# A change to a kernel

A Trainium2 kernel in raw Bass. Each change is traced through the code before it is run; then its result is given, and at the end why.

## The inputs

From the reference program:

~~~python
D_MODEL = 1024
BATCH = 1
SEQ = 512
DEPTH = 1
DEC_BATCH = 8
DEC_SEQ = 4
PAST_LEN = 4096
PAGE_SIZE = 128
GLA_HEADS = 4
GLA_DK = D_MODEL // 16
GLA_DV = D_MODEL // 8
GLA_QK = GLA_HEADS * GLA_DK
GLA_V = GLA_HEADS * GLA_DV
GLA_RANK = 16
GLA_TAU = 16.0
GLA_CHUNK = 64
M_HEADS = 4
M_DH = D_MODEL // 8
M_WIDTH = M_HEADS * M_DH
M_CHUNK = 64
CONV_W = 4
FORGET_BIAS = 3.0
R_WIDTH = D_MODEL // 2
R_BLOCKS = 8
R_BS = R_WIDTH // R_BLOCKS
R_C = 8.0
D_FF = 2816
FFN_CONV_W = 3
N_BRANCH = 3
EPS = 1e-6
IN_SIZES = (GLA_QK, GLA_QK, GLA_V, GLA_V, GLA_RANK,
            M_WIDTH, M_HEADS, M_HEADS, M_WIDTH,
            R_WIDTH, R_WIDTH,
            N_BRANCH * D_MODEL)
D_IN = sum(IN_SIZES)
D_BRANCH = GLA_V + M_WIDTH + R_WIDTH
kernel_name = 'hybrid_gla_mlstm_rglru_convffn_step'
~~~

The reference program's inputs, by name, type and shape:

~~~text
x_prompt: float32 [1, 512, 1024]
x_sample: float32 [8, 4, 1024]
state_gla_S: float32 [1, 8, 4, 64, 128]
state_mlstm_C: float32 [1, 8, 4, 128, 128]
state_mlstm_n: float32 [1, 8, 4, 128]
state_mlstm_m: float32 [1, 8, 4]
state_mlstm_conv: float32 [1, 8, 3, 512]
state_rglru_h: float32 [1, 8, 512]
state_rglru_conv: float32 [1, 8, 3, 512]
state_ffn_conv: float32 [1, 8, 2, 5632]
norm_mix_g: float32 [1, 1024]
w_in: float32 [1, 1024, 6680]
b_in: float32 [1, 6680]
w_gla_a2: float32 [1, 16, 256]
b_gla_a2: float32 [1, 256]
gla_norm_g: float32 [1, 512]
mlstm_conv_w: float32 [1, 4, 512]
mlstm_conv_b: float32 [1, 512]
w_mlstm_q: float32 [1, 4, 128, 128]
w_mlstm_k: float32 [1, 4, 128, 128]
w_mlstm_v: float32 [1, 4, 128, 128]
mlstm_norm_g: float32 [1, 512]
rglru_conv_w: float32 [1, 4, 512]
rglru_conv_b: float32 [1, 512]
w_rglru_r: float32 [1, 8, 64, 64]
b_rglru_r: float32 [1, 512]
w_rglru_i: float32 [1, 8, 64, 64]
b_rglru_i: float32 [1, 512]
rglru_lambda: float32 [1, 512]
w_branch: float32 [1, 1536, 1024]
w_out: float32 [1, 1024, 1024]
norm_ffn_g: float32 [1, 1024]
w_up: float32 [1, 1024, 5632]
ffn_conv_w: float32 [1, 3, 5632]
ffn_conv_b: float32 [1, 5632]
w_down: float32 [1, 2816, 1024]
norm_f_g: float32 [1024]
~~~

## The kernel

This version passes the check below. Parts that the changes do not touch are left out, as marked.

~~~python
from contextlib import ExitStack
import numpy as np
import concourse.bass as bass
from concourse import mybir
F32 = mybir.dt.float32
F32R = mybir.dt.float32r
ALU = mybir.AluOpType
ACT = mybir.ActivationFunctionType
X = mybir.AxisListType.X
P = 128
D_MODEL, SEQ, NB, LS = 1024, 512, 8, 4
TS = NB * LS
T = SEQ + TS
HT = T // 2
DK, DV, H = 64, 128, 4
RANK = 16
CHUNK = 64
NCH = SEQ // CHUNK
MCH = 128
NMC = SEQ // MCH
CW, FW = 4, 3
D_FF = 2816
NF = D_FF // P
KD = D_MODEL // P
# ... lines 25 to 33 left out
PW = CW - 1 + SEQ
SW = CW - 1 + LS
PADM = PW + NB * SW
CONVM = PADM - (CW - 1)
# ... lines 38 to 41 left out
U_SMALL, U_QKV, U_MU, U_RX, U_RY, U_GG, U_MO, U_GB = 0, 1, 9, 13, 17, 21, 25, 29
# ... lines 43 to 50 left out
P_G1, P_G2, P_GG, P_MG, P_MCW, P_MCB, P_RCW, P_RCB, P_BR, P_BI, P_LAM = 52, 60, 68, 72, 76, 92, 96, 112, 116, 120, 124
P_FW, P_FB, P_A2 = 128, 128 + 3 * 2 * NF, 128 + 4 * 2 * NF
PAR_N = P_A2 + 2
# ... lines 54 to 63 left out
def layer(nc, io):
    ctx = ExitStack()
    with ctx:
        sems = {}
        def s(name):
            if name not in sems:
                sems[name] = ctx.enter_context(nc.semaphore("s_" + name))
            return sems[name]
        BASE = 16512
        def at(name, shape, off, dt=F32):
            return nc.alloc_sbuf_tensor_at(name, shape, dt, offset=BASE + off)
# ... lines 75 to 78 left out
        RB = up32(553 * 4)
# ... lines 80 to 88 left out
        par = at("par", [P, PAR_N], o + 1024)
        cst = at("cst", [P, 8], o + 2272)
        o += 2304
        gv = at("gv", [P, H, T], o)
# ... lines 93 to 105 left out
        qk = at("qk", [P, 4, T], o)
        qz = at("qz", [P, 2, 2, T], o + 4 * TB)
# ... lines 108 to 113 stand in the diff
        gst = at("gst", [P, 2, P], o + 6 * TB + 2048)
        ogh = at("ogh", [P, H, T], o, F32R)
# ... lines 116 to 118 left out
        rx = at("rx", [P, 4, PADM], o)
        orh = at("orh", [P, 4, PADM], o, F32R)
        o += RXB
        ry = at("ry", [P, 4, T], o)
        orl = at("orl", [P, 4, T], o, F32R)
        ml = at("ml", [P, KD, T], o - RXB, F32R)
        o += 4 * TB
        pm = at("pm", [P, 4, PADM], o)
        xs2 = at("xs2", [TS, D_MODEL], o)
        o += RXB
        w0 = o
# ... lines 130 to 137 left out
        xp2 = at("xp2", [P, 4, D_MODEL], w0 + 8 * TB)
        rows = [at(f"row{i}", [4, 553], w0 + i * RB) for i in range(9)]
        rowf, lf, ra, rl0, ri0, rm, rF, rmm, rr = rows
        rowi = at("rowi", [4, T], w0 + 9 * RB)
        big = at("big", [P, T], w0 + 10 * RB)
# ... lines 143 to 149 stand in the diff
        junk = at("junk", [P, D_MODEL], m0_)
        gvt = at("gvt", [CHUNK, H, DV], m0_)
        ket = at("ket", [CHUNK, 2, P], m0_ + 2048)
        gat = at("gat", [CHUNK, H, CHUNK], m0_ + 3072)
        ot = at("ot", [CHUNK, H, DV], m0_ + 4096)
# ... lines 155 to 165 left out
        bd = at("bd", [P, 2, 4, P], o + 11552)
        ch = at("ch", [P, NB, P], o + 11552)
        cols = at("cols", [P, 5, 100], o + 15648)
        ecol = at("ecol", [P, 5, 68], o + 17664)
        rowb = at("rowb", [4, T], o + 19040)
# ... lines 171 to 178 stand in the diff
        dcb = sml[:, 32:80]
        nt = sml[:, 80:112]
        c4 = sml[:, 112:116]
        mstat = sml[:, 116:126]
        h0t = sml[:, 128:160]
        gsum, grs = sml[:, 160:164], sml[:, 164:168]
        mden, mrec, msum, mrs = (sml[:, 168 + 4 * i:172 + 4 * i] for i in range(4))
        lz, lz2, lp = (sml[:, 184 + 4 * i:188 + 4 * i] for i in range(3))
# ... lines 187 to 205 left out
        fstat = at("fstat", [P, 10], f2 + 6016 + 2 * TB)
        assert BASE + f2 + 6016 + 2 * TB + 64 <= 229368
# ... lines 208 to 217 stand in the diff
        def halves(i):
            return pair(i).rearrange("p (a b) -> p a b", a=2)[:, :, 0:HT]
        def split(ap):
            return ap.rearrange("p (a b) -> p a b", a=2)
        def bank(i):
            return ps[:, i * 512:(i + 1) * 512]
        def sam(ap, width=SW):
            return ap.rearrange("p (b w) -> p b w", w=width)
# ... lines 226 to 230 left out
        def prompt_cols(k):
            return slice(CHUNK * k, CHUNK * (k + 1)) if k < NCH else slice(SEQ, T)
        def mcols(c):
            return slice(MCH * c, MCH * (c + 1)) if c < NMC else slice(SEQ, T)
        visits = {}
# ... lines 236 to 265 stand in the diff
        @block.sync
        def _(sp):
# ... lines 268 to 273 left out
            def load(slot, src, kt):
                sp.dma_start(stage[:, slot, 0:kt], src).then_inc(s(f"stage{slot}"), 16)
# ... lines 276 to 300 left out
            for n, name in enumerate(("w_rglru_r", "w_rglru_i")):
                for r in range(2):
                    src = io[name][0].rearrange("(t r) d e -> r d t e", r=2)[r]
# ... lines 304 to 306 left out
            for n in range(3):
                gates = tiles(w_in, C_GATE + GATE_OF[n] * D_MODEL, KD)
                rows_ = BRANCH_ROWS[n]
                outs = w_branch[rows_:rows_ + 512, :].rearrange("(k p) (m c) -> m p k c", p=P, c=P)
                u0 = U_GB + KD * n
                def pair_of_units(i):
                    for r in range(2):
                        slot = (u0 + r) % 2
# ... lines 315 to 351 left out
        def _(pool):
            done = [0]
            def then(ins):
                done[0] += 1
                ins.then_inc(s("pool_step"), 1)
                pool.wait_ge(s("pool_step"), done[0])
# ... lines 358 to 391 left out
        def _(pe):
            mm = nc.tensor.matmul
            def tr(out, in_, k):
                return nc.tensor.transpose(out, in_, ident[0:k, 0:k])
# ... lines 396 to 431 left out
            def v_a2(_):
# ... lines 433 to 440 left out
            def v_rows(_):
# ... lines 442 to 449 left out
            def v_gla(k):
# ... lines 451 to 458 left out
                if 1 <= k <= NCH + 1:
                    c = k - 1
                    n = CHUNK if c < NCH else TS
                    cs = prompt_cols(c)
# ... lines 463 to 479 left out
                if k <= NCH:
                    n = CHUNK if k < NCH else TS
                    cs = prompt_cols(k)
                    if k == 0:
                        pe.wait_ge(s("ke"), 1)
                        pe.wait_ge(s("evac"), U_MU)
                        pe.wait_ge(s("cols"), 1)
                        pe.wait_ge(s("ecol"), 1)
                    else:
                        pe.wait_ge(s("gvt"), k)
                        pe.wait_ge(s("gat"), k)
# ... lines 491 to 498 left out
                if 1 <= k <= NCH:
                    if k >= 2:
                        pe.wait_ge(s("t3_copied"), k - 1)
                    for j in range(2):
                        ins = mm(bank(7)[:, j * 256:(j + 1) * 256], ket[:, j, :], gvt[:, 2 * j:2 * j + 2, :],
                                 start=True, stop=True)
                    ins.then_inc(s("ds"), 1)
            def v_gd(h):
                pe.wait_ge(s("vb"), h + 1)
# ... lines 508 to 524 stand in the diff
                if i == 0:
                    pe.wait_ge(s("bd_in"), 64)
                    pe.wait_ge(s("ss_new"), H)
# ... lines 528 to 537 stand in the diff
                pe.wait_ge(s("or"), 4)
                pe.wait_ge(s("rg_copied"), 4)
                for i in range(4):
                    ins = tr(bank(4)[0:9, i * P:(i + 1) * P], rhn[:, i, :], P)
                ins.then_inc(s("state_tr"), 1)
            def v_mqk(_):
                pe.wait_ge(s("wq_in"), 48)
                pe.wait_ge(s("state_rows"), 3)
# ... lines 546 to 554 left out
            def v_mA(c):
                n = MCH if c < NMC else TS
                cs = mcols(c)
# ... lines 558 to 560 left out
                else:
                    pe.wait_ge(s("mC"), c)
# ... lines 563 to 573 left out
            def v_mB(c):
# ... lines 575 to 599 left out
            def v_sH(h):
                pe.wait_ge(s(f"ch_in{h}"), 16)
                if h == 0:
                    pe.wait_ge(s("mkv"), NMC + 1)
                    pe.wait_ge(s("pt"), NMC + 1)
# ... lines 605 to 609 left out
            def v_sI(h):
# ... lines 611 to 620 left out
                ins.then_inc(s("sI"), 1)
            def v_mout(_):
                pe.wait_ge(s("ch_new"), H)
                pe.wait_ge(s("m3_copied"), NMC + 1)
                for h in range(H):
                    tr(bank(4)[:, h * P:(h + 1) * P], ct[:, h, 0:P], P)
                tr(bank(5)[0:H, 0:P], ct[:, :, P], P)
# ... lines 628 to 634 stand in the diff
                for what, k in visits.get((u, part), []):
                    parts[what](k)
            def gb_unit(n, slot, hi, lo, u, between=None):
                pe.wait_ge(s("lo"), u + 1)
                pe.wait_ge(s("gate_ev"), n)
                gemm(halves(0), slot, 0, KT_IN, x_of(xh), x_of(xl)).then_inc(s("gate_mm"), 1)
# ... lines 641 to 643 left out
                gemm(halves(1), slot, KT_IN, 4, x_of(hi), x_of(lo)).then_inc(s("gemm"), 1)
            start()
            pe.wait_ge(s("xl"), KD)
            for u in range(U_GB):
                if u >= 2:
                    pe.wait_ge(s("evac"), u - 1)
                unit(u, u % 2, u % 2, xh, xl)
                visit(u, 0)
            pe.wait_ge(s("evac"), U_GB)
# ... lines 653 to 737 left out
        def _(act):
            func = nc.scalar.activation
            done = [0]
            def then(ins):
                done[0] += 1
                ins.then_inc(s("act_step"), 1)
                act.wait_ge(s("act_step"), done[0])
            eps, one = cst[:, 0:1], cst[:, 1:2]
            outs = [0]
# ... lines 747 to 749 left out
            def hi(u):
                slot, kt = u % 2, kt_of(u)
# ... lines 752 to 759 left out
            def hi_at(k, u0, kt):
                slot = u0 % 2
# ... lines 762 to 801 left out
            def evac(u):
                src = halves(u % 2)
# ... lines 804 to 826 left out
                else:
# ... lines 828 to 831 left out
                    ins = func(split(mo[:, i, :]), src, ACT.Sigmoid, bias=par[:, PB_MO + i:PB_MO + i + 1])
                ins.then_inc(s("evac"), 1)
            a2v = ps[:, 2048:4096].rearrange("p (j a b) -> p j a b", j=2, a=2)[:, :, :, 0:HT]
            def v_a2(_):
                act.wait_ge(s("a2"), 1)
# ... lines 837 to 849 stand in the diff
            def v_rows(_):
                act.wait_ge(s("cols"), 1)
                func(dcb, bank(5)[:, P:P + 48], ACT.Exp)
                func(ecol[:, 0:4, :], cols[:, 0:4, 32:100], ACT.Exp)
# ... lines 854 to 864 stand in the diff
                    func(dec[:, 16 * j:16 * j + NCH], bc[:, j, CHUNK - 1:SEQ:CHUNK], ACT.Exp, scale=1.0 / 16)
                    ins = func(dec[:, 16 * j + NCH:16 * j + 16], bc[:, j, SEQ + LS - 1:T:LS], ACT.Exp, scale=1.0 / 16)
                ins.then_inc(s("dec"), 1)
            def v_gla(k):
                if k >= 2:
# ... lines 870 to 872 left out
                    func(gv[:, :, prompt_cols(c)], bank(7)[:, 0:H * CHUNK].rearrange("p (h t) -> p h t", h=H)[:, :, 0:n],
                         ACT.Copy).then_inc(s("t3_copied"), 1)
                if 1 <= k <= NCH + 1:
                    c = k - 1
                    n = CHUNK if c < NCH else TS
                    act.wait_ge(s("t2"), c + 1)
                    if c:
                        act.wait_ge(s("on"), c)
                    func(ot[0:n], bank(6)[0:n].rearrange("p (h d) -> p h d", h=H), ACT.Copy).then_inc(s("ot"), 1)
                if k <= NCH:
# ... lines 883 to 886 left out
                    func(ket[0:n], bank(5)[0:n, 0:2 * P].rearrange("p (j d) -> p j d", j=2), ACT.Copy).then_inc(s("ket"), 1)
                    func(gvt[0:n], bank(4)[0:n].rearrange("p (h d) -> p h d", h=H), ACT.Copy).then_inc(s("gvt"), 1)
                if 1 <= k <= NCH + 1:
# ... lines 890 to 897 stand in the diff
                        store(io["p_gla_S"][0, 0].rearrange("(j r) k v -> r k j v", r=2)[r], gst[64 * r:64 * r + 64])
            def v_cs(w):
                act.wait_ge(s("state_tr"), w + 1)
                r = (rout, rout2)[w]
                func(r[:], bank(4 + w)[0:27], ACT.Copy).then_inc(s("state_rows"), 1)
                act.wait_ge(s("state_rows"), w + 1)
                name = ("mlstm_conv", "rglru_conv")[w]
# ... lines 905 to 941 stand in the diff
                    func(mcv[:, h, 0:SEQ], acc[:, 0:SEQ], ACT.Silu)
                    func(mcv[:, h, SEQ:T].rearrange("p (b t) -> p b t", t=LS),
                         acc[:, PW:PW + NB * SW].rearrange("p (b w) -> p b w", w=SW)[:, :, 0:LS], ACT.Silu).then_inc(s("mcv"), 1)
            def v_mqk(_):
                for h in range(H):
# ... lines 947 to 949 left out
                    func(split(mq[:, h, :]), halves(2), ACT.Copy).then_inc(s("mq"), 1)
                act.dma_start(ch_buf[0][:], io["state_mlstm_C"][0].rearrange("b h v k -> h v b k")[0])\
                   .then_inc(s("ch_in0"), 16)
            def v_mA(c):
                n = MCH if c < NMC else TS
                act.wait_ge(s("mA"), c + 1)
                if c:
                    act.wait_ge(s("mU"), min(c, NMC))
                for h in range(H):
                    func(kw[0:n, h, :], bank(4)[0:n, h * P:(h + 1) * P], ACT.Copy, scale=ecol[0:n, c, 64 + h:65 + h])
                func(vt[0:n, :, 0:P], bank(5)[0:n].rearrange("p (h d) -> p h d", h=H), ACT.Copy).then_inc(s("mkv"), 1)
                act.wait_ge(s("arg"), c + 1)
                for h in range(H):
                    ins = func(arg[0:n, h, 0:n], arg[0:n, h, 0:n], ACT.Exp, bias=cols[0:n, c, h:h + 1])
# ... lines 964 to 971 stand in the diff
                n = MCH if c < NMC else TS
                act.wait_ge(s("m3"), c + 1)
                func(mq[:, :, mcols(c)], bank(6).rearrange("p (h t) -> p h t", h=H)[:, :, 0:n], ACT.Copy)\
                    .then_inc(s("m3_copied"), 1)
            def v_sH(h):
                if h == 0:
                    act.wait_ge(s("mkv"), NMC + 1)
# ... lines 979 to 984 stand in the diff
                func(cts[:, :, 0:P], ps[:, 2048:3072].rearrange("p (b k) -> p b k", b=NB), ACT.Copy).then_inc(s("cts"), 1)
            def v_sI(h):
# ... lines 987 to 996 stand in the diff
                act.wait_ge(s("state_tr"), 4)
                act.wait_ge(s("hn"), NMC + 1)
                func(arg[:], bank(4).rearrange("p (h k) -> p h k", h=H), ACT.Copy).then_inc(s("state_rows"), 1)
                func(pt[0:NB * H, 0:2, :], bank(5)[0:NB * H, 0:2 * P].rearrange("p (a k) -> p a k", a=2), ACT.Copy)\
                    .then_inc(s("state_rows"), 1)
                act.wait_ge(s("state_rows"), 5)
# ... lines 1003 to 1017 stand in the diff
                for what, k in visits.get((u, part), []):
                    parts[what](k)
            for u in range(U_GB):
# ... lines 1021 to 1024 left out
            def gate(n, col):
# ... lines 1026 to 1028 left out
                func(split(sg[:]), halves(0), ACT.Sigmoid, bias=col).then_inc(s("gate_ev"), 1)
# ... lines 1030 to 1037 left out
            def gb_mlstm(i, r, hi_next):
# ... lines 1039 to 1041 left out
                func(mh[:, bass.ds(i * 2 + r, 1), :], mix[:, bass.ds(i * 2 + r, 1), :], ACT.Copy).then_inc(s("mh"), 1)
# ... lines 1043 to 1046 left out
            for r in range(2):
                i = KD // 2 - 1
                gate(i * 2 + (2 * KD + r), par[:, PB_GATE + KD + 2 * i + r:PB_GATE + KD + 2 * i + r + 1])
# ... lines 1050 to 1055 stand in the diff
                    m = bass.ds(i * 2 + r, 1)
                    act.wait_ge(s("x1"), i * 2 + (r + 1))
# ... lines 1058 to 1061 left out
            def up_hi(j):
# ... lines 1063 to 1065 left out
                func(dst[:, SEQ:T].rearrange("p (b t) -> p b t", t=LS),
                     fsam(hp[:, FPW:PADF])[:, :, 0:LS], ACT.Copy).then_inc(s("hh"), 1)
# ... lines 1068 to 1072 left out
            func(split(rstd[:]), halves(2), ACT.Sqrt, bias=eps, scale=1.0 / D_MODEL).then_inc(s("std"), 1)
# ... lines 1074 to 1087 left out
            for g in range(6):
                n = (8 if g < 5 else 2 * NF - 40) * P
                act.wait_ge(s("fns_tr"), g + 1)
                func(fout[:, 8 * g * P:8 * g * P + n], pair(2 + g % 2)[0:2 + 2 * NB, 0:n], ACT.Copy).then_inc(s("fout"), 1)
# ... lines 1092 to 1105 left out
            act.wait_ge(s("out"), outs[0])
        @block.vector
        def _(dve):
            v = nc.vector
            done = [0]
            def then(ins):
# ... lines 1112 to 1118 stand in the diff
                                                 op0=ALU.mult, op1=ALU.add)
                    if j < taps - 1:
                        then(ins)
                return ins
# ... lines 1123 to 1126 left out
            v.memset(bd[:], 0.0).then_inc(s("cleared"), 1)
# ... lines 1128 to 1134 left out
            v.tensor_copy(par[:], bank(4)[:, 0:PAR_N]).then_inc(s("par"), 1)
# ... lines 1136 to 1142 left out
            v.tensor_copy(nt, bank(5)[:, 224:256]).then_inc(s("par"), 1)
# ... lines 1144 to 1159 left out
            def v_a2(_):
# ... lines 1161 to 1178 left out
                v.scalar_tensor_tensor(out=c4, in0=lp, scalar=8.0, in1=lz2, op0=ALU.mult, op1=ALU.add).then_inc(s("c4"), 1)
# ... lines 1180 to 1182 left out
            def v_rows(_):
# ... lines 1184 to 1213 left out
                v.tensor_tensor(rr[:, NMC:NMC + NB], last[1], before[1], ALU.add).then_inc(s("rows"), 1)
# ... lines 1215 to 1217 left out
            def v_gprep(_):
                dve.wait_ge(s("evac"), U_MU)
                dve.wait_ge(s("decays"), 1)
                for r in range(2):
                    q = slice(64 * r, 64 * r + 64)
                    v.scalar_tensor_tensor(out=qz[q, :, r, :], in0=qk[q, 0:2, :], scalar=float(DK) ** -0.5, in1=g1[q],
                                           op0=ALU.mult, op1=ALU.mult).then_inc(s("qz"), 1)
                dve.wait_ge(s("qz"), 2)
                dve.wait_ge(s("decays"), 2)
                v.tensor_tensor(kd[:], qk[:, 2:4, :], kd[:], ALU.mult)
                for j in range(2):
                    v.tensor_tensor(g1[:, j, 0:SEQ].rearrange("p (c t) -> p c t", t=CHUNK),
                                    each(bc[:, j, CHUNK - 1:SEQ:CHUNK], CHUNK),
                                    bc[:, j, 0:SEQ].rearrange("p (c t) -> p c t", t=CHUNK), ALU.subtract)
                    ins = v.tensor_tensor(g1[:, j, SEQ:T].rearrange("p (c t) -> p c t", t=LS),
                                          each(bc[:, j, SEQ + LS - 1:T:LS], LS),
                                          bc[:, j, SEQ:T].rearrange("p (c t) -> p c t", t=LS), ALU.subtract)
                ins.then_inc(s("db"), 1)
                dve.wait_ge(s("ee"), 1)
                v.tensor_tensor(qk[:, 2:4, :], qk[:, 2:4, :], g1[:], ALU.mult).then_inc(s("ke"), 1)
            def v_gla(k):
                if k <= NCH:
# ... lines 1240 to 1247 left out
                    v.tensor_tensor(gat[0:n, :, 0:n], a, mask.unsqueeze(1).broadcast_to([n, H, n]), ALU.mult)\
                        .then_inc(s("gat"), 1)
# ... lines 1250 to 1267 left out
                if 1 <= k <= NCH + 1:
                    c = k - 1
                    n = CHUNK if c < NCH else TS
                    dve.wait_ge(s("ot"), c + 1)
# ... lines 1272 to 1290 stand in the diff
                    dve.wait_ge(s("t2"), NCH + 1)
                    dve.wait_ge(s("gvt"), NCH + 1)
# ... lines 1293 to 1301 left out
            def v_gfin(_):
                dve.wait_ge(s("evac"), U_MO)
                dve.wait_ge(s("t3_copied"), NCH + 1)
                for h in range(H):
                    ins = v.scalar_tensor_tensor(out=gv[:, h, :], in0=gv[:, h, :], scalar=par[:, P_GG + h:P_GG + h + 1],
                                                 in1=gg[:, h, :], op0=ALU.mult, op1=ALU.mult)
# ... lines 1308 to 1351 stand in the diff
                v.memset(vt[:, :, P:P + 1], 1.0)
                v.memset(ct[:], 0.0).then_inc(s("ct0"), 1)
                dve.wait_ge(s("ct0"), 1)
            def v_mqk(_):
# ... lines 1356 to 1358 left out
            def v_mA(c):
                n = MCH if c < NMC else TS
                dve.wait_ge(s("mA"), c + 1)
                if c:
                    dve.wait_ge(s("mB"), c)
                mask = negm[:] if c < NMC else negs[:]
                v.tensor_tensor(arg[0:n, :, 0:n], bank(7)[0:n].rearrange("p (h t) -> p h t", h=H)[:, :, 0:n],
                                mask.unsqueeze(1).broadcast_to([n, H, n]), ALU.add).then_inc(s("arg"), 1)
# ... lines 1367 to 1369 left out
            def head_out(c, n):
# ... lines 1371 to 1373 left out
                then(v.reciprocal(mrec[0:n], mden[0:n]))
                then(v.tensor_tensor(arg[0:n], num[0:n, :, 0:P], num[0:n, :, 0:P], ALU.mult))
                then(v.tensor_reduce(msum[0:n], arg[0:n], X, ALU.add))
# ... lines 1377 to 1382 stand in the diff
                dve.wait_ge(s("mB"), c + 1)
                if c:
# ... lines 1385 to 1396 left out
            def v_mC(c):
                if c < NMC:
# ... lines 1399 to 1403 left out
                    ins.then_inc(s("mC"), 1)
                    dve.wait_ge(s("mC"), c + 1)
# ... lines 1406 to 1413 left out
            def v_sI(h):
# ... lines 1415 to 1420 left out
                dve.wait_ge(s("sI"), h + 1)
                v.tensor_tensor(nh, nh, bank(7)[:, 256:256 + NB], ALU.add)
                then(v.tensor_scalar(ti[0:TS, h, :], bank(6)[0:TS, 0:129], ecol[0:TS, NMC, h:h + 1], None, ALU.mult))
                v.tensor_tensor(num[0:TS, h, :], ti[0:TS, h, :], bank(7)[0:TS, 0:129], ALU.add).then_inc(s("snum"), 1)
                v.tensor_tensor(c_[:], c_[:], ps[:, 2048:3072].rearrange("p (b k) -> p b k", b=NB), ALU.add)\
                    .then_inc(s("ch_new"), 1)
            def v_sN(_):
                dve.wait_ge(s("snum"), H)
                dve.wait_ge(s("m3"), NMC)
                head_out(NMC, TS)
                v.nop().then_inc(s("num"), 1)
            def v_mfin(_):
                dve.wait_ge(s("evac"), U_GB)
                dve.wait_ge(s("m3_copied"), NMC + 1)
# ... lines 1435 to 1437 left out
                ins.then_inc(s("gated"), 1)
                dve.wait_ge(s("branch_hi"), 2)
                dve.wait_ge(s("mqk_mm"), 2 * H)
# ... lines 1441 to 1448 stand in the diff
                    parts[what](k)
            for u in range(U_GB):
                visit(u, 0)
            def mixed(n, u, dst, add):
# ... lines 1453 to 1459 left out
                v.tensor_tensor(dst, dst, sg[:], ALU.add).then_inc(s("br_ev"), 1)
# ... lines 1461 to 1464 left out
            with dve.Fori(0, KD // 2) as i:
                for r in range(2):
                    n = i * 2 + (2 * KD + r)
                    m = bass.ds(i * 2 + r, 1)
# ... lines 1469 to 1475 stand in the diff
            v.memset(up[:, :, 0:FW - 1], 0.0)
            v.memset(ssa[:], 0.0).then_inc(s("ssa"), 1)
            def residual(k, r):
# ... lines 1479 to 1481 left out
                v.tensor_tensor(split(x), split(x), halves(r), ALU.add).then_inc(s("x1"), 1)
                dve.wait_ge(s("x1"), k * 2 + (r + 1))
                dve.wait_ge(s("sq"), k * 2 + (r + 1))
                v.tensor_tensor(ssa[:], ssa[:], hp[:, 0:T], ALU.add).then_inc(s("ssa"), 1)
                dve.wait_ge(s("xh2"), k * 2 + (r + 1))
                g = par[:, bass.ds(k * 2 + (P_G2 + r), 1)] if not isinstance(k, int) else par[:, P_G2 + 2 * k + r:P_G2 + 2 * k + r + 1]
                v.scalar_tensor_tensor(out=xl[:, m, :].rearrange("p a t -> p (a t)"), in0=x, scalar=g,
                                       in1=xh[:, m, :].rearrange("p a t -> p (a t)").bitcast(F32),
                                       op0=ALU.mult, op1=ALU.subtract).then_inc(s("xl2"), 1)
# ... lines 1491 to 1501 left out
            def up_tile(j, r):
                f = j + NF * r
                dve.wait_ge(s("gemm"), j * 2 + (U_UP + r + 1))
                src, row = halves(r), up[:, r, :]
# ... lines 1506 to 1565 left out
def kernel(**inputs):
# ... lines 1567 to 1569 left out
    arrays, io = {}, {}
    for name, value in inputs.items():
        a = np.ascontiguousarray(value)
        arrays[name] = a
        io[name] = nc.dram_tensor(name, a.shape, mybir.dt.from_np(a.dtype), kind="ExternalInput").ap()
    for name, shape in _shapes():
        io[name] = nc.dram_tensor(name, shape, F32, kind="ExternalOutput").ap()
# ... lines 1577 to 1579 left out
~~~

## The check

Each version is built for the chip and then run in the instruction-level simulator with its race detector on. The run must end, and the outputs must be finite and agree with the reference within bounds. A version can fail by a data race, a semaphore race, a deadlock, NaN or inf, wrong values, a read of memory that it has not written, or a refusal by the build. The simulator fills memory that was never written with NaN and refuses most reads of bytes that still belong to an earlier tile.

## Change 1, to the kernel above

~~~diff
--- before.py
+++ after.py
@@ -108,6 +108,8 @@
         mix = at("mix", [P, KD, T], o)
         o += 8 * TB
         g1 = at("g1", [P, 2, T], o)
+        rout = at("rout", [27, 512], o)
+        rout2 = at("rout2", [27, 512], o + 2048)
         kd = at("kd", [P, 2, T], o + 2 * TB)
         bc = at("bc", [P, 2, T], o + 4 * TB)
         gsq = at("gsq", [P, H, P], o + 6 * TB)
@@ -143,7 +145,7 @@
         ss = at("ss", [P, 2, NB, P], w0)
         vb = at("vb", [TS, NB, P], w0 + 8192)
         qb = at("qb", [P, 2, 2, NB, TS], w0 + 12288)
-        rt = [at(f"rt{i}", [P, PADM], w0 + i * 2304) for i in range(6)]
+        rt = [at(f"rt{i}", [P, PADM], w0 + 12288 + i * 2304) for i in range(6)]
         cts = at("cts", [P, NB, P + 1], w0)
         kwb = at("kwb", [TS, NB, P], w0 + 4128)
         m0_ = w0 + 12 * TB
@@ -171,8 +173,9 @@
         ga = at("ga", [RANK, T], o + 21216)
         sg = at("sg", [P, T], o + 21216)
         sml = at("sml", [P, 208], o + 23392)
-        ns = at("ns", [P, 4, 27], o + 24224)
-        o += 24672
+        ns = at("ns", [P, 2, 4, 27], o + 21216)
+        rhn = at("rhn", [P, 4, 9], o + 24224)
+        o += 24384
         assert BASE + o <= 229368, (BASE + o, 229368)
         ch_buf = [ch, at("ch1", [P, NB, P], w0 - RXB), at("ch2", [P, NB, P], w0 - RXB + 4096)]
         dec = sml[:, 0:32]
@@ -208,10 +211,7 @@
         fout = at("fout", [2 + 2 * NB, 2 * D_FF], 36864)
         gfb = at("gfb", [P, D_MODEL], 36864 + 22528)
         yo = at("yo", [P, 2, D_MODEL], 36864 + 26624)
-        rout = at("rout", [27, 512], w0 + 13824)
-        rout2 = at("rout2", [27, 512], w0 + 13824 + 2048)
-        rhn = at("rhn", [P, 4, 9], w0 + 13824 + 4096)
-        hrow = at("hrow", [9, 512], w0 + 13824 + 4096 + 160)
+        hrow = at("hrow", [9, 512], w0 + 8192)
         ps = ctx.enter_context(nc.psum_tensor("ps", [P, 8 * 512], F32))
         def pair(i):
             return ps[:, i * 1024:(i + 1) * 1024]
@@ -236,30 +236,33 @@
         def plan(u, part, *what):
             visits.setdefault((u, part), []).extend(what)
         plan(1, 0, ("a2", 0))
+        plan(3, 0, ("decays", 0))
         plan(5, 0, ("rows", 0))
         plan(8, 0, ("gprep", 0))
         for k in range(NCH + 3):
             plan(10 + k, 0, ("gla", k))
-        plan(20, 0, ("cs", 0), ("cs", 1))
         for h in range(H):
-            plan(21 + h, 0, ("gd", h))
+            plan(20 + h, 0, ("gd", h))
+        plan(23, 0, ("csn", 0), ("rgc", 0))
         plan(24, 0, ("gfin", 0))
-        plan(24, 0, ("rg", 0))
-        for i in range(1, 4):
-            plan(24 + i, 0, ("rg", i))
-        plan(28, 0, ("rh", 0))
-        plan(28, 0, ("mprep", 0))
-        plan(31, 0, ("mqk", 0))
-        slots = [(u, p) for u in range(32, U_GB + 2 * KD) for p in (1, 0)]
+        for i in range(4):
+            plan(24 + 2 * i, 0, ("rg", i))
+            plan(25 + 2 * i, 0, ("rgo", i))
+        plan(27, 0, ("cs", 0), ("cs", 1))
+        plan(31, 0, ("rh", 0))
+        plan(32, 1, ("mprep", 0))
+        plan(32, 0, ("mqk", 0))
+        slots = [(u, p) for u in range(33, U_GB + 2 * KD) for p in (1, 0)]
         seq = []
         for c in range(NMC):
-            seq += [("mA", c), ("mB", c), ("mC", c)]
-        seq += [("mA", NMC)]
+            seq += [[("mA", c)], [("mB", c)], [("mC", c)]]
+        seq += [[("mA", NMC)]]
         for h in range(H):
-            seq += [("sH", h), ("sI", h)]
-        seq += [("sN", 0), ("mC", NMC), ("mout", 0), ("mfin", 0)]
-        for at_, what in zip(slots, seq):
-            plan(*at_, what)
+            seq += [[("sH", h)], [("sI", h)]]
+        seq[-1].append(("sN", 0))
+        seq += [[("mC", NMC)], [("mout", 0), ("mfin", 0)]]
+        for slot, steps in zip(slots, seq):
+            plan(*slot, *steps)
         assert len(slots) >= len(seq)
         ctx.enter_context(nc.allow_non_contiguous_dma(reason="a few small states and biases"))
         block = ctx.enter_context(nc.Block())
@@ -508,17 +511,16 @@
                 if h:
                     pe.wait_ge(s("ss_new"), h)
                 else:
-                    pe.wait_ge(s("state_rows"), 2)
+                    pe.wait_ge(s("gvt"), NCH + 1)
+                    pe.wait_ge(s("gat"), NCH + 1)
                 for g in range(2):
                     ins = mm(bank(4 + g), ket[0:TS, h // 2, :], vb[:, 4 * g:4 * g + 4, :], start=True, stop=True)
                 ins.then_inc(s("sds"), 1)
             def v_cs(w):
-                pe.wait_ge(s("ns"), w + 1)
-                if w == 0:
-                    pe.wait_ge(s("gvt"), NCH + 1)
-                    pe.wait_ge(s("gat"), NCH + 1)
+                pe.wait_ge(s("ns"), 1)
+                pe.wait_ge(s("rg_copied"), 2)
                 for i in range(4):
-                    ins = tr(bank(4 + w)[0:27, i * P:(i + 1) * P], ns[:, i, :], P)
+                    ins = tr(bank(4 + w)[0:27, i * P:(i + 1) * P], ns[:, w, i, :], P)
                 ins.then_inc(s("state_tr"), 1)
             def v_rg(i):
                 pe.wait_ge(s("xc"), i + 1)
@@ -528,10 +530,12 @@
                     pe.wait_ge(s("t3_copied"), NCH + 1)
                 else:
                     pe.wait_ge(s("rg_copied"), i)
+                if i == 2:
+                    pe.wait_ge(s("state_rows"), 2)
                 for w in range(2):
                     for r in range(2):
                         n = CONVM // 2
-                        ins = mm(bank(4 + 2 * w + r)[:, 0:n], bd[:, w, i, :], rt[0][:, r * n:(r + 1) * n],
+                        ins = mm(bank(4 + 2 * w + r)[:, 0:n], bd[:, w, i, :], rt[i % 2][:, r * n:(r + 1) * n],
                                  start=True, stop=True)
                 ins.then_inc(s("rg_mm"), 1)
             def v_rh(_):
@@ -628,7 +632,7 @@
                 tr(bank(5)[0:NB * H, P:2 * P], nt, P).then_inc(s("state_tr"), 1)
             def nothing(_):
                 pass
-            parts = {"a2": v_a2, "rows": v_rows, "gprep": nothing, "gla": v_gla, "gd": v_gd, "gfin": nothing,
+            parts = {"a2": v_a2, "csn": nothing, "decays": nothing, "rgc": nothing, "rgo": nothing, "rows": v_rows, "gprep": nothing, "gla": v_gla, "gd": v_gd, "gfin": nothing,
                      "cs": v_cs, "rg": v_rg, "rh": v_rh, "mprep": nothing, "mqk": v_mqk, "mA": v_mA, "mB": v_mB,
                      "mC": v_mC, "sH": v_sH, "sI": v_sI, "sN": nothing, "mout": v_mout, "mfin": nothing}
             def visit(u, part):
@@ -837,13 +841,14 @@
                 for j in range(2):
                     func(split(g1[:, j, :]), a2v[:, j], ACT.Abs, bias=par[:, P_A2 + j:P_A2 + j + 1]).then_inc(s("g_abs"), 1)
                 act.wait_ge(s("g_abs"), 2)
+                func(lz, par[:, P_LAM:P_LAM + 4], ACT.Abs)
                 then(func(ra[:, 0:T], rowf[:, 0:T], ACT.Abs))
-                then(func(g1[:], g1[:], ACT.Exp, scale=-1.0))
+                func(g1[:], g1[:], ACT.Exp, scale=-1.0)
+                func(lz, lz, ACT.Exp, scale=-1.0).then_inc(s("lam"), 1)
                 then(func(ra[:, 0:T], ra[:, 0:T], ACT.Exp, scale=-1.0))
                 func(g1[:], g1[:], ACT.Ln, bias=one).then_inc(s("g_ln"), 1)
                 func(ra[:, 0:T], ra[:, 0:T], ACT.Ln, bias=one[0:4]).then_inc(s("row_ln"), 1)
-                then(func(lz, par[:, P_LAM:P_LAM + 4], ACT.Abs))
-                func(lz, lz, ACT.Exp, scale=-1.0).then_inc(s("lam"), 1)
+            def v_decays(_):
                 act.wait_ge(s("bc"), 2)
                 func(g1[:], bc[:], ACT.Exp, scale=1.0 / 16).then_inc(s("decays"), 1)
                 func(kd[:], bc[:], ACT.Exp, scale=-1.0 / 16).then_inc(s("decays"), 1)
@@ -854,11 +859,11 @@
                 func(ecol[0:TS, 4, :], cols[0:TS, 4, 32:100], ACT.Exp).then_inc(s("ecol"), 1)
                 store(io["p_mlstm_m"].rearrange("l b h -> h (l b)"), rm[:, SEQ:SEQ + 1])
                 store(io["s_mlstm_m"].rearrange("l b h -> h (l b)"), rm[:, SEQ + 5:SEQ + 5 * NB + 1:5])
+            def v_gprep(_):
                 act.wait_ge(s("out"), outs[0])
                 for h in range(H):
                     act.dma_start(ss[64 * (h % 2):64 * (h % 2) + 64, h // 2], io["state_gla_S"][0].rearrange("b h k v -> h k b v")[h])\
                        .then_inc(s("ss_in"), 16)
-            def v_gprep(_):
                 act.wait_ge(s("db"), 1)
                 func(g1[:], g1[:], ACT.Exp, scale=1.0 / 16).then_inc(s("ee"), 1)
                 for j in range(2):
@@ -890,8 +895,7 @@
                     c = k - 1
                     n = CHUNK if c < NCH else TS
                     act.wait_ge(s("gsum"), c + 1)
-                    then(func(grs[0:n], gsum[0:n], ACT.Ln, bias=eps[0:n], scale=1.0 / DV))
-                    func(grs[0:n], grs[0:n], ACT.Exp, scale=-0.5).then_inc(s("grs"), 1)
+                    func(grs[0:n], gsum[0:n], ACT.Sqrt, bias=eps[0:n], scale=1.0 / DV).then_inc(s("grs"), 1)
                 if k == NCH:
                     act.wait_ge(s("gstate"), NCH)
                     for r in range(2):
@@ -905,37 +909,37 @@
                 store(io["p_" + name][0, 0], r[0:3])
                 store(io["s_" + name][0].rearrange("b w c -> (b w) c"), r[3:27])
             def v_gfin(_):
+                act.wait_ge(s("gated"), 1)
+                act.wait_ge(s("out"), outs[0])
+                func(ogh[:], gv[:], ACT.Copy).then_inc(s("branch_hi"), 1)
                 act.wait_ge(s("ss_new"), H)
                 for h in range(H):
                     store(io["s_gla_S"][0].rearrange("b h k v -> h k b v")[h], ss[64 * (h % 2):64 * (h % 2) + 64, h // 2])
-                act.wait_ge(s("out"), outs[0])
-                act.nop().then_inc(s("stored"), 1)
-                act.wait_ge(s("gated"), 1)
-                func(ogh[:], gv[:], ACT.Copy).then_inc(s("branch_hi"), 1)
             def v_rg(i):
                 act.wait_ge(s("rg_mm"), i + 1)
                 if i:
-                    act.wait_ge(s("or"), i)
+                    act.wait_ge(s("rg_o"), i)
                 c0 = CONVM // 2
                 v = [pair(2 + w).rearrange("p (a b) -> p a b", a=2)[:, :, 0:c0] for w in range(2)]
-                func(rt[1][:, 0:CONVM].rearrange("p (a b) -> p a b", a=2), v[0], ACT.Sigmoid, bias=par[:, P_BR + i:P_BR + i + 1])
-                func(rt[2][:, 0:CONVM].rearrange("p (a b) -> p a b", a=2), v[1], ACT.Sigmoid, bias=par[:, P_BI + i:P_BI + i + 1])\
+                func(rt[2][:, 0:CONVM].rearrange("p (a b) -> p a b", a=2), v[0], ACT.Sigmoid, bias=par[:, P_BR + i:P_BR + i + 1])
+                func(rt[3][:, 0:CONVM].rearrange("p (a b) -> p a b", a=2), v[1], ACT.Sigmoid, bias=par[:, P_BI + i:P_BI + i + 1])\
                     .then_inc(s("rg_copied"), 1)
                 act.wait_ge(s("rg_copied"), i + 1)
                 act.wait_ge(s("c4"), 1)
-                then(func(rt[1][:, 0:CONVM], rt[1][:, 0:CONVM], ACT.Tanh, scale=c4[:, i:i + 1]))
-                func(rt[3][:, 0:CONVM], rt[1][:, 0:CONVM], ACT.Sqrt).then_inc(s("rg_u"), 1)
+                then(func(rt[2][:, 0:CONVM], rt[2][:, 0:CONVM], ACT.Tanh, scale=c4[:, i:i + 1]))
+                func(rt[4][:, 0:CONVM], rt[2][:, 0:CONVM], ACT.Sqrt).then_inc(s("rg_u"), 1)
+            def v_rgo(i):
                 act.wait_ge(s("rg_o"), i + 1)
-                func(orh[:, i, 0:T], rt[4][:, 0:T], ACT.Copy).then_inc(s("orh"), 1)
+                func(orh[:, i, 0:T], rt[5][:, 0:T], ACT.Copy).then_inc(s("orh"), 1)
             def v_rh(_):
                 act.wait_ge(s("state_tr"), 3)
                 func(hrow[:], bank(4)[0:9], ACT.Copy).then_inc(s("state_rows"), 1)
                 act.wait_ge(s("state_rows"), 3)
                 store(io["p_rglru_h"][0], hrow[0:1])
                 store(io["s_rglru_h"][0], hrow[1:9])
+            def v_mprep(_):
                 act.wait_ge(s("out"), outs[0])
                 act.nop().then_inc(s("stored"), 1)
-            def v_mprep(_):
                 for h in range(H):
                     act.wait_ge(s("mconv"), h + 1)
                     acc = macc[h % 2]
@@ -964,8 +968,7 @@
                 ins.then_inc(s("mE"), 1)
             def rms_of(c, n):
                 act.wait_ge(s("msum"), c + 1)
-                then(func(mrs[0:n], msum[0:n], ACT.Ln, bias=eps[0:n], scale=1.0 / P))
-                func(mrs[0:n], mrs[0:n], ACT.Exp, scale=-0.5).then_inc(s("mrs"), 1)
+                func(mrs[0:n], msum[0:n], ACT.Sqrt, bias=eps[0:n], scale=1.0 / P).then_inc(s("mrs"), 1)
             def v_mB(c):
                 rms_of(c, MCH)
             def v_mC(c):
@@ -979,6 +982,10 @@
                     for q in (1, 2):
                         act.dma_start(ch_buf[q][:], io["state_mlstm_C"][0].rearrange("b h v k -> h v b k")[q])\
                            .then_inc(s(f"ch_in{q}"), 16)
+                if h == 1:
+                    act.wait_ge(s("ch_out"), 16)
+                    act.dma_start(ch_buf[0][:], io["state_mlstm_C"][0].rearrange("b h v k -> h v b k")[3])\
+                       .then_inc(s("ch_in3"), 16)
                 act.wait_ge(s("ch_tr"), h + 1)
                 if h:
                     act.wait_ge(s("sI"), h)
@@ -987,10 +994,6 @@
                 act.wait_ge(s("ch_new"), h + 1)
                 act.dma_start(io["s_mlstm_C"][0].rearrange("b h v k -> h v b k")[h], ch_buf[h % 3][:])\
                    .then_inc(s("ch_out"), 16)
-                if h == 0:
-                    act.wait_ge(s("ch_out"), 16)
-                    act.dma_start(ch_buf[0][:], io["state_mlstm_C"][0].rearrange("b h v k -> h v b k")[3])\
-                       .then_inc(s("ch_in3"), 16)
             def v_sN(_):
                 rms_of(NMC, TS)
             def v_mout(_):
@@ -1003,15 +1006,13 @@
                 store(io["p_mlstm_C"][0, 0].rearrange("h v k -> v h k"), arg[:])
                 store(io["p_mlstm_n"][0, 0], pt[0:H, 0, :])
                 store(io["s_mlstm_n"][0].rearrange("b h k -> (b h) k"), pt[0:NB * H, 1, :])
-                act.wait_ge(s("out"), outs[0])
-                act.nop().then_inc(s("stored"), 1)
             def v_mfin(_):
                 act.wait_ge(s("ch_out"), 64)
                 act.wait_ge(s("gated"), 2)
                 func(omh[:], mq[:], ACT.Copy).then_inc(s("branch_hi"), 1)
             def nothing(_):
                 pass
-            parts = {"a2": v_a2, "rows": v_rows, "gprep": v_gprep, "gla": v_gla, "gd": nothing, "gfin": v_gfin,
+            parts = {"a2": v_a2, "csn": nothing, "decays": v_decays, "rgc": nothing, "rgo": v_rgo, "rows": v_rows, "gprep": v_gprep, "gla": v_gla, "gd": nothing, "gfin": v_gfin,
                      "cs": v_cs, "rg": v_rg, "rh": v_rh, "mprep": v_mprep, "mqk": v_mqk, "mA": v_mA, "mB": v_mB,
                      "mC": v_mC, "sH": v_sH, "sI": v_sI, "sN": v_sN, "mout": v_mout, "mfin": v_mfin}
             def visit(u, part):
@@ -1050,6 +1051,8 @@
                 hi(U_OUT + r)
                 act.wait_ge(s("br_ev"), 3 * KD - 1 + r)
                 func(mh[:, 2 * i + r, :], mix[:, 2 * i + r, :], ACT.Copy).then_inc(s("mh"), 1)
+            act.wait_ge(s("out"), outs[0])
+            act.nop().then_inc(s("stored"), 1)
             with act.Fori(0, KD // 2) as i:
                 for r in range(2):
                     hi_at(i, U_OUT + 2 + r, KT_IN)
@@ -1112,7 +1115,7 @@
                 done[0] += 1
                 ins.then_inc(s("dve_step"), 1)
                 dve.wait_ge(s("dve_step"), done[0])
-            def conv(out, row, n, taps, w, b, bias):
+            def conv(out, row, n, taps, w, b):
                 then(v.tensor_scalar(out, row[:, 0:n], w(0), b, ALU.mult, ALU.add))
                 for j in range(1, taps):
                     ins = v.scalar_tensor_tensor(out=out, in0=row[:, j:j + n], scalar=w(j), in1=out,
@@ -1272,19 +1275,17 @@
                     then(v.tensor_tensor(gsq[0:n], ot[0:n], ot[0:n], ALU.mult))
                     v.tensor_reduce(gsum[0:n], gsq[0:n], X, ALU.add).then_inc(s("gsum"), 1)
                     dve.wait_ge(s("grs"), c + 1)
+                    then(v.reciprocal(grs[0:n], grs[0:n]))
                     if c:
                         dve.wait_ge(s("t3"), c)
                     v.tensor_tensor(on[0:n], ot[0:n], each(grs[0:n], DV), ALU.mult).then_inc(s("on"), 1)
-            def v_cs(w):
-                src = (pm, rx)[w]
-                if w == 0:
-                    dve.wait_ge(s("evac"), U_RY)
-                if w:
-                    dve.wait_ge(s("state_tr"), w)
-                for i in range(4):
-                    v.tensor_copy(ns[:, i, 0:3], src[:, i, SEQ:PW])
-                    ins = v.tensor_copy(ns[:, i, 3:27].rearrange("p (b w) -> p b w", w=3),
-                                        sam(src[:, i, PW:PADM])[:, :, LS:SW])
+            def v_csn(_):
+                dve.wait_ge(s("evac"), U_RY)
+                for w, src in enumerate((pm, rx)):
+                    for i in range(4):
+                        v.tensor_copy(ns[:, w, i, 0:3], src[:, i, SEQ:PW])
+                        ins = v.tensor_copy(ns[:, w, i, 3:27].rearrange("p (b w) -> p b w", w=3),
+                                            sam(src[:, i, PW:PADM])[:, :, LS:SW])
                 ins.then_inc(s("ns"), 1)
             def v_gd(h):
                 if h == 0:
@@ -1308,44 +1309,45 @@
                 ins.then_inc(s("gated"), 1)
                 dve.wait_ge(s("branch_hi"), 1)
                 v.tensor_tensor(ogl[:], gv[:], ogh[:].bitcast(F32), ALU.subtract).then_inc(s("og"), 1)
+            def v_rgc(i):
+                dve.wait_ge(s("evac"), U_RY)
+                if i == 0:
+                    dve.wait_ge(s("t2"), NCH + 1)
+                conv(rt[i % 2][:, 0:CONVM], rx[:, i, :], CONVM, CW, lambda j: par[:, P_RCW + 4 * j + i:P_RCW + 4 * j + i + 1],
+                     par[:, P_RCB + i:P_RCB + i + 1]).then_inc(s("xc"), 1)
+                dve.wait_ge(s("xc"), i + 1)
             def v_rg(i):
-                n = CONVM
-                xc, u, gi, b, r, a = (t[:, 0:n] for t in rt)
-                dve.wait_ge(s("evac"), U_GG)
-                if i == 0:
-                    dve.wait_ge(s("stored"), 1)
-                    dve.wait_ge(s("state_rows"), 2)
-                conv(xc, rx[:, i, :], n, CW, lambda j: par[:, P_RCW + 4 * j + i:P_RCW + 4 * j + i + 1],
-                     par[:, P_RCB + i:P_RCB + i + 1], None).then_inc(s("xc"), 1)
-                dve.wait_ge(s("xc"), i + 1)
+                if i < 3:
+                    v_rgc(i + 1)
+                xc = rt[i % 2][:, 0:CONVM]
+                a, h, b, r = (t[:, 0:CONVM] for t in rt[2:])
                 dve.wait_ge(s("rg_u"), i + 1)
-                if i:
-                    dve.wait_ge(s("orh"), i)
-                then(v.tensor_scalar(r, u, 1.0, None, ALU.add))
+                then(v.tensor_scalar(r, a, 1.0, None, ALU.add))
                 then(v.reciprocal(r, r))
-                then(v.scalar_tensor_tensor(out=a, in0=u, scalar=1.0, in1=r, op0=ALU.subtract, op1=ALU.mult, reverse0=True))
+                then(v.scalar_tensor_tensor(out=a, in0=a, scalar=1.0, in1=r, op0=ALU.subtract, op1=ALU.mult, reverse0=True))
+                v.tensor_tensor(h, h, xc, ALU.mult)
                 then(v.scalar_tensor_tensor(out=b, in0=b, scalar=2.0, in1=r, op0=ALU.mult, op1=ALU.mult))
-                then(v.tensor_tensor(gi, gi, xc, ALU.mult))
-                then(v.tensor_tensor(b, b, gi, ALU.mult))
-                then(v.memset(rt[5][:, PW - 1:PW - 1 + 7 * NB:SW], 0.0))
-                then(v.tensor_copy(rt[3][:, PW - 1:PW - 1 + 7 * NB:SW], h0t[:, NB * i:NB * i + NB]))
-                then(v.tensor_tensor_scan(u, a, b, 0.0, ALU.mult, ALU.add))
-                v.tensor_copy(rhn[:, i, 0:1], rt[1][:, SEQ - 1:SEQ])
-                v.tensor_copy(rhn[:, i, 1:9], rt[1][:, PW + LS - 1:PADM:SW])
-                v.tensor_tensor(rt[4][:, 0:SEQ], rt[1][:, 0:SEQ], ry[:, i, 0:SEQ], ALU.mult)
-                v.tensor_tensor(rt[4][:, SEQ:T].rearrange("p (b t) -> p b t", t=LS), sam(rt[1][:, PW:PADM])[:, :, 0:LS],
+                then(v.tensor_tensor(b, b, h, ALU.mult))
+                v.memset(rt[2][:, PW - 1:PW - 1 + 7 * NB:SW], 0.0)
+                then(v.tensor_copy(rt[4][:, PW - 1:PW - 1 + 7 * NB:SW], h0t[:, NB * i:NB * i + NB]))
+                then(v.tensor_tensor_scan(h, a, b, 0.0, ALU.mult, ALU.add))
+                v.tensor_copy(rhn[:, i, 0:1], h[:, SEQ - 1:SEQ])
+                v.tensor_copy(rhn[:, i, 1:9], rt[3][:, PW + LS - 1:PADM:SW])
+                v.tensor_tensor(r[:, 0:SEQ], h[:, 0:SEQ], ry[:, i, 0:SEQ], ALU.mult)
+                v.tensor_tensor(r[:, SEQ:T].rearrange("p (b t) -> p b t", t=LS), sam(rt[3][:, PW:PADM])[:, :, 0:LS],
                                 ry[:, i, SEQ:T].rearrange("p (b t) -> p b t", t=LS), ALU.mult).then_inc(s("rg_o"), 1)
                 dve.wait_ge(s("rg_o"), i + 1)
+            def v_rgo(i):
                 dve.wait_ge(s("orh"), i + 1)
-                v.tensor_tensor(orl[:, i, :], rt[4][:, 0:T], orh[:, i, 0:T].bitcast(F32), ALU.subtract).then_inc(s("or"), 1)
+                v.tensor_tensor(orl[:, i, :], rt[5][:, 0:T], orh[:, i, 0:T].bitcast(F32), ALU.subtract).then_inc(s("or"), 1)
             def v_mprep(_):
-                dve.wait_ge(s("stored"), 2)
+                dve.wait_ge(s("stored"), 1)
                 for h in range(H):
                     if h >= 2:
                         dve.wait_ge(s("mcv"), h - 1)
                     conv(macc[h % 2][:, 0:CONVM], pm[:, h, :], CONVM, CW,
                          lambda j: par[:, P_MCW + 4 * j + h:P_MCW + 4 * j + h + 1],
-                         par[:, P_MCB + h:P_MCB + h + 1], None).then_inc(s("mconv"), 1)
+                         par[:, P_MCB + h:P_MCB + h + 1]).then_inc(s("mconv"), 1)
                 dve.wait_ge(s("og"), 1)
                 for h in range(H):
                     v.tensor_copy(mus[:, h, :].rearrange("p (b t) -> p b t", t=LS), sam(pm[:, h, PW:PADM])[:, :, CW - 1:SW])
@@ -1377,6 +1379,7 @@
                 then(v.tensor_tensor(msum[0:n], msum[0:n], mrec[0:n], ALU.mult))
                 v.tensor_tensor(msum[0:n], msum[0:n], mrec[0:n], ALU.mult).then_inc(s("msum"), 1)
                 dve.wait_ge(s("mrs"), c + 1)
+                then(v.reciprocal(mrs[0:n], mrs[0:n]))
                 then(v.tensor_tensor(mrec[0:n], mrec[0:n], mrs[0:n], ALU.mult))
                 v.tensor_tensor(ti[0:n, :, 0:P], num[0:n, :, 0:P], each(mrec[0:n], P), ALU.mult).then_inc(s("hn"), 1)
             def v_mB(c):
@@ -1441,8 +1444,8 @@
                 v.tensor_tensor(oml[:], mq[:], omh[:].bitcast(F32), ALU.subtract).then_inc(s("om"), 1)
             def nothing(_):
                 pass
-            parts = {"a2": v_a2, "rows": v_rows, "gprep": v_gprep, "gla": v_gla, "gd": v_gd, "gfin": v_gfin,
-                     "cs": v_cs, "rg": v_rg, "rh": nothing, "mprep": v_mprep, "mqk": v_mqk, "mA": v_mA, "mB": v_mB,
+            parts = {"a2": v_a2, "csn": v_csn, "decays": nothing, "rgc": v_rgc, "rgo": v_rgo, "rows": v_rows, "gprep": v_gprep, "gla": v_gla, "gd": v_gd, "gfin": v_gfin,
+                     "cs": nothing, "rg": v_rg, "rh": nothing, "mprep": v_mprep, "mqk": v_mqk, "mA": v_mA, "mB": v_mB,
                      "mC": v_mC, "sH": v_sH, "sI": v_sI, "sN": v_sN, "mout": nothing, "mfin": v_mfin}
             def visit(u, part):
                 for what, k in visits.get((u, part), []):
@@ -1469,7 +1472,7 @@
                     mixed(n, i * 2 + (U_GB + 2 * KD + r), mix[:, m, :].rearrange("p a t -> p (a t)"), True)
                     dve.wait_ge(s("mh"), i * 2 + (r + 1))
                     v.tensor_tensor(ml[:, m, :], mix[:, m, :], mh[:, m, :].bitcast(F32), ALU.subtract).then_inc(s("ml"), 1)
-            dve.wait_ge(s("stored"), 3)
+            dve.wait_ge(s("stored"), 2)
             for j in range(KD):
                 dve.wait_ge(s("xt_tr"), j + 1)
                 v.tensor_copy(xt[:, j, :], pair(2 + j % 2)[:, 0:T]).then_inc(s("xt"), 1)
~~~

### Trace

1. The hunks, in order.
   - `rout`, `rout2` move to offsets `o` and `o + 2048`, beside `g1`.
   - `rt[0..5]` move up 12288 bytes.
   - `ns` doubles and goes onto `ga`/`sg`; `rhn` gets its own bytes at `o+24224`.
   - `hrow` moves to `w0+8192`.
   - The plan gains decays, csn, rgc and rgo, with gd at units 20-23, rg at 24, 26, 28, 30, cs at 27, rh at 31 and mprep/mqk at 32.
   - PE waits change in gd, cs and rg, and the rg matmul reads `rt[i % 2]`.
   - ACT: reordered a2, split decays, `ss` loads in gprep, Sqrt for `grs` and `mrs`, gfin reordered, rg buffers renamed, `stored` reduced from 3 to 2, `ch_in3` issued in `sH(1)`.
   - DVE: csn, rgc, rg and rgo split, two reciprocals added, `stored` waits renumbered.

2. Sizes. PADM = 515 + 8*7 = 571, so a row is 2284 bytes, within 2304. Six `rt` rows run from w0+12288 to w0+26112, and `m0_ = w0 + 12 * TB` with TB = 2176 is w0+26112, an exact fit. `rhn` takes 144 bytes at `o+24224`, and `o` grows by 24384 instead of 24672, so the total shrinks. `ns` takes 2*4*27*4 = 864 bytes, below `sml` at 23392.

3. Does `rt` trample `qb`, which spans w0+12288 to 16384? The first `rt[0]` write is rgc(0) at unit 23, after `dve.wait_ge(s("t2"), NCH + 1)`. `ss` and `vb` lie below 12288. The exact PE line reading `qb` is left out; the printed t2 wait covers the last GLA step.

4. The `ns` bytes. csn writes at unit 23, PE reads at 27 behind `pe.wait_ge(s("ns"), 1)`. `sg` is first written by the gate after unit 29's matmul, which PE issues after the transposes. ACT has also waited for `state_tr` before copying both results. That closes it.

5. The a2 reorder. `lz` Abs precedes a `then` on `ra`, and `lz` Exp follows that wait; ACT is strict FIFO. `g1` Exp likewise precedes a waited instruction before its Ln. decays(0) at unit 3 still waits `bc` 2 before it overwrites `g1`, and gprep at unit 8 waits `decays`. Nothing printed between units 1 and 3 needs decays.

6. The gd hunk. The plan puts gla(10) and then gd(0) on unit 20. PE gd(0) waits `gvt` 9 and `gat` 9, so banks 4 and 5 have been read out before it writes them. rg(0) waits `ss_new` 4 and `t3_copied` 9, covering banks 4, 5 and 7.

7. RG trips.
   - Trip 0: rgc(0) fills `rt[0]`; PE reads it, ACT writes rt2, rt3, rt4. DVE runs rgc(1) into `rt[1]`, waits `rg_u` 1, and leaves h in rt3 and the product in rt5.
   - Trip 1: rgo(0) has run at unit 25, where DVE waits `orh` 1. ACT waits `rg_o` 1 before rt2 is rewritten. rgc(2) rewrites `rt[0]`; DVE had waited `rg_u` 1, which follows `rg_mm` 1.
   - Trip 3 has the same form without rgc.
   `a, h, b, r` unpack four tensors. The `h*xc` product has no wait of its own, but the next DVE instruction is waited before `b*h`, and the queue is FIFO. `orh[:, i]` covers `rx` row i, whose conv and csn reads precede it.

8. Banks in cs. PE waits `rg_copied` 2 before writing banks 4 and 5; rg(2) waits `state_rows` 2 before reuse. ACT at unit 27 runs rgo(1), needing `rg_o` 2 from DVE's unit 26, then both cs steps. No cycle appears.

9. Who else owns the new `rout` bytes? The printed sequence is `g1 = at("g1", [P, 2, T], o)`, then kd, bc, gsq, gst, then `ogh = at("ogh", [P, H, T], o, F32R)`, with no change to `o` among them. `ogh` therefore covers bytes 0 to 8704 from that base, and `rout` plus `rout2` cover 0 to 4096 of it on partitions 0 to 26. T = 544, so these bytes are `ogh` head 0 (0-2176) and most of head 1.

10. When is each written? ACT writes `func(ogh[:], gv[:], ACT.Copy)` in gfin at unit 24. ACT writes `func(r[:], bank(4 + w)[0:27], ACT.Copy)` in cs at unit 27, later on the same strict FIFO queue. `ogh` is never rewritten in a printed line. Formerly `rout` was at w0+13824, clear of it.

11. Is `ogh` dead by unit 27? It is the high half of the GLA branch: its only printed reader is `ogl = gv - ogh` at unit 24, and the branch matmul is `gemm(halves(1), slot, KT_IN, 4, x_of(hi), x_of(lo))` inside `gb_unit`. Those units begin at U_GB = 29. Which third belongs to GLA is left out, but every third follows unit 27. PE thus multiplies `w_branch` by the conv-state rows on partitions 0-26 for heads 0 and 1. `ogl` holds only the small residual of the true value, so it cannot make up the loss.

12. Is this a race first? PE rg(2) at unit 28 waits `state_rows` 2, which orders the `rout` writes before the branch reads. The DVE read of `ogh` in gfin precedes the conv giving `xc` 2; PE rg(1) needs that, ACT's `rg_copied` 2 follows, and PE cs waits it. The stores of `rout` only read. Every access is ordered, and the contents are finite projection and state values: neither NaN nor unwritten bytes.

13. Remaining places. `hrow` uses the `vb` bytes, dead since gd(3), and misses `ss`, still being stored. `stored` is now 1 before DVE mprep and 2 before DVE's `xt` copies, matching two ACT nops. `ch_in3` follows `ch_out` 16 in `sH(1)`, when only head 0's store has been issued. Sqrt followed by reciprocal equals the old Ln/Exp form, and the `mrs` reciprocal is waited. rg(2), rg(3) now end at 31, inside the GB units; if the RG-LRU branch came first that would block, but the branch order is left out.

14. Weighing: a certain overwrite of live `ogh` data on every schedule, with ordered accesses, should give finite but wrong layer outputs. A deadlock from branch order or a race in unprinted aliases is only possible. The forecast is wrong values.

Verdict before the run: it gives wrong values (chance of passing: 5 in 100).

### Result

The version read memory that it had not written, or went out of bounds.

~~~text
RuntimeError: Attempt to read data for sbuf tensor ogh_80 (id: 37) accessed memory that's potentially conflicting with
  - rout_74 (line 74, 
~~~

## Trying a fix

Steps 9 to 11 found this. `ogh_80` (id 37) is the live tile read, `rout_74` its overwriter; line 74 is the return in `at`, and the message is cut there. `rout`, `rout2` need dead bytes: `vb`'s 4096. `hrow` then moves to `rt[0]`, avoiding their pending stores.

~~~diff
--- before.py
+++ after.py
@@ -109,6 +109,4 @@
         o += 8 * TB
         g1 = at("g1", [P, 2, T], o)
-        rout = at("rout", [27, 512], o)
-        rout2 = at("rout2", [27, 512], o + 2048)
         kd = at("kd", [P, 2, T], o + 2 * TB)
         bc = at("bc", [P, 2, T], o + 4 * TB)
@@ -212,5 +210,7 @@
         gfb = at("gfb", [P, D_MODEL], 36864 + 22528)
         yo = at("yo", [P, 2, D_MODEL], 36864 + 26624)
-        hrow = at("hrow", [9, 512], w0 + 8192)
+        rout = at("rout", [27, 512], w0 + 8192)
+        rout2 = at("rout2", [27, 512], w0 + 10240)
+        hrow = at("hrow", [9, 512], w0 + 12288)
         ps = ctx.enter_context(nc.psum_tensor("ps", [P, 8 * 512], F32))
         def pair(i):
~~~

The two rows exactly fill `vb`, dead after gd(3), which precedes the cs transposes on PE. `hrow` takes 2048 bytes of `rt[0]`, last used by rg(2); PE waits `or` 4 before its transposes. The `out` wait in mprep covers the stores of all three before `stored` 1, and no count changes. A left-out tile on these bytes, or a later fault hidden by this early stop, remains possible, but a pass is more likely. Chance of passing: 83 in 100.

The patched version failed with a data race.

~~~text
RaceCondition: Single-core race (core 0)
WRITE(rt5_116) without proper synchronization with prior op READ(rt5_116) which is DVE instruction #269, but this WRITE is only synchronized with DVE instructions through #268.
Prior Instruction I-6999 : DVE TensorTensor wait:S[s_orh]>=3 out=[dt.float32r@orl_84_set+1088:[[2176, 128], [1, 544]]] in=[dt.float32@rt5_116_set:[[571, 128], [1, 544]], dt.float32@orh_82_set+1142:[[2284, 128], [1, 544]]] op=AluOpType.subtract  update:S[s_or]++1
Current Instruction I-7004 : DVE TensorScalarPtr wait:S[s_rg_u]>=4 out=[dt.float32@rt5_116_set:[[571, 128], [1, 568]]] in=[dt.float32@rt2_113_set:[[571, 128], [1, 568]], 1] op0=AluOpType.add reverse0=False op1=AluOpType.bypass reverse1=False apply_transpose=False is_tensor_scalar_addr=False is_scalar_tensor_tensor=False is_tensor_tensor_scan=False negate_second_output=False  update:S[s_dve_step]++1
~~~

### A second try, on top of the first

The `ogh` refusal is gone; a data race that the early stop hid now shows. I-6999 is `v_rgo(2)` at unit 29: it reads `rt5_116` as DVE #269 and updates `s_or`, which DVE never waits on. I-7004, `rg_u` 4, is the first write of `v_rg(3)` at unit 30, into `r`, the same `rt[5]`; its waits reach only #268. In trips 1 and 2 `v_rgc(i + 1)` stands between, and its `xc` wait covers the read. Trip 3 skips it under `if i < 3`, a line of the change. DVE needs a wait for `or` at count i before `r` is written. Placed in `v_rg`, it covers every trip without depending on the convolution; after trip 3, PE's `or` 4 and then `stored` already order later DVE writes.

~~~diff
--- before.py
+++ after.py
@@ -1322,4 +1322,6 @@
                 xc = rt[i % 2][:, 0:CONVM]
                 a, h, b, r = (t[:, 0:CONVM] for t in rt[2:])
+                if i:
+                    dve.wait_ge(s("or"), i)
                 dve.wait_ge(s("rg_u"), i + 1)
                 then(v.tensor_scalar(r, a, 1.0, None, ALU.add))
~~~

Before trip i DVE has already issued i `rgo` subtractions, each adding one to `or`, so the wait is met by its own earlier work and cannot deadlock; PE's `or` 4 count is unchanged. For trip 3 it covers #269 exactly. No bytes move. The remaining risk is a fault after unit 30, in mprep, the sampled mLSTM steps or left-out aliases, which neither run is shown to have reached. A pass is likelier than not. Chance of passing: 80 in 100.

The patched version passed the check.

The pass, after the race stop, bears out both repairs together; no chip ran the patched version. The move of `rout` and `rout2` cures the overwrite, and the `or` wait closes the reported race. That wait matters in trip 3; in trips 1 and 2 it is already covered. Given up are the places beside `g1`, and `hrow` at `w0 + 8192`. "which DVE never waits on" holds for the printed lines only.

## Why change 1 failed

The deciding rule comes from the stated check: most reads of bytes that another tensor has since written are refused, and such a refusal stops the run before any value is compared. Which instruction made the refused read is likely PE's GLA branch matmul. Before the change, `rout` and `ogh` shared no bytes.

The second fault has its own rule: the race detector asks that a compute write that reuses a row be ordered behind the row's last read by a wait or an explicit drain, on the same engine too. Neither run shows whether a chip, whose Vector queue is in order, would be harmed by this write after a read. Before the change each `v_rg(i)` began with `conv`, whose waited instructions stood between the `orl` subtraction of the previous trip and the next write of the row that it read. Moving the convolution one trip ahead removed them from trip 3.

A chip would be harmed by the overwrite too (not run): the code orders it before the matmul, which would multiply conv-state rows as GLA output.

The trace in hindsight. Steps 9 to 11 found the real overwrite. Step 12 is right about the order of the `rout` writes and the finite contents. The false step is 14, which assumed that an ordered, finite overwrite reaches the comparison. The stated check refuses most reads of another tile's data, and `ogh` and `rout` are separate `at(...)` tensors, so step 14 should have forecast a refused read instead of wrong values.

Step 7 is also incomplete, and the second run shows it. It said "Trip 3 has the same form without rgc" and never asked what the missing `rgc` had ordered. It followed `rt[5]` forward to the product, not from the `orl` read in `v_rgo` to the next write of `r`. On the last trip only `rg_u` is waited, which does not cover that DVE read.

The possible deadlock from branch order in step 13 did not materialise: the patched version keeps the plan and passed.

To carry over. When a scratch buffer is moved onto an aliased region, list every name at that offset and find each one's last read. If a live tensor is overwritten under another name, this checker refuses most reads of it before any wrong value is compared, however well ordered the accesses are. When a loop is software-pipelined, check the last trip by itself: the work that it skips may have carried the wait that protects a reused row.
